# A change to a kernel

A Trainium2 kernel in Tile. Each change is traced through the code before it is run; then its result is given, and at the end why.

## The inputs

From the reference program:

~~~python
D_MODEL = 2048
BATCH = 1
SEQ = 256
DEPTH = 1
D_MIX = D_MODEL
D_FOX = D_MIX // 2
D_HGRN = D_MIX - D_FOX
FOX_HEADS = 8
FOX_HEAD_DIM = D_FOX // FOX_HEADS
HGRN_EXPAND = 128
HGRN_HEADS = D_HGRN // HGRN_EXPAND
HGRN_DV = D_HGRN // HGRN_HEADS
D_FF = 5632
CONV_WIDTH = 3
PLE_DIM = 256
Q_BLOCK = 128
CHUNK = 64
EPS = 1e-6
OFF_FOX_K = D_FOX
OFF_FOX_V = 2 * D_FOX
OFF_FOX_F = 3 * D_FOX
OFF_HG_Q = OFF_FOX_F + FOX_HEADS
OFF_HG_F = OFF_HG_Q + D_HGRN
OFF_HG_I = OFF_HG_F + D_HGRN
OFF_HG_G = OFF_HG_I + D_HGRN
N_IN = OFF_HG_G + D_HGRN
kernel_name = 'fox_hgrn2_parallel_hybrid_block'
_drawn_inputs = setup_inputs
def setup_inputs(seed: int = 0) -> dict:
    key = jax.random.key(seed)
    ks = jax.random.split(key, 20)
    f32 = jnp.float32
    def nrm(k, shape, fan_in):
        return jax.random.normal(k, shape, f32) * fan_in ** -0.5
    def gain(k, shape):
        return 1.0 + 0.01 * jax.random.normal(k, shape, f32)
    return {
        'x': jax.random.normal(ks[0], (BATCH, SEQ, D_MODEL), f32),
        'p': jax.random.normal(ks[1], (DEPTH, BATCH, SEQ, PLE_DIM), f32),
        'g_mix_pre': gain(ks[2], (DEPTH, D_MODEL)),
        'w_in': nrm(ks[3], (DEPTH, D_MODEL, N_IN), D_MODEL),
        'b_fox_f': jax.random.uniform(ks[4], (DEPTH, FOX_HEADS), f32, minval=1.0, maxval=4.0),
        'w_hgrn_lb': 0.1 * jax.random.normal(ks[5], (DEPTH, D_HGRN), f32),
        'g_hgrn_out': gain(ks[6], (DEPTH, HGRN_DV)),
        'w_out': nrm(ks[7], (DEPTH, D_MIX, D_MODEL), D_MIX),
        'g_mix_post': gain(ks[8], (DEPTH, D_MODEL)),
        'g_ffn_pre': gain(ks[9], (DEPTH, D_MODEL)),
        'w_up': nrm(ks[10], (DEPTH, D_MODEL, 2 * D_FF), D_MODEL),
        'conv_w': nrm(ks[11], (DEPTH, CONV_WIDTH, 2 * D_FF), CONV_WIDTH),
        'conv_b': 0.01 * jax.random.normal(ks[12], (DEPTH, 2 * D_FF), f32),
        'w_down': nrm(ks[13], (DEPTH, D_FF, D_MODEL), D_FF),
        'g_ffn_post': gain(ks[14], (DEPTH, D_MODEL)),
        'g_ple_in': gain(ks[15], (DEPTH, D_MODEL)),
        'w_ple_gate': nrm(ks[16], (DEPTH, D_MODEL, D_MODEL), D_MODEL),
        'w_ple_proj': nrm(ks[17], (DEPTH, PLE_DIM, D_MODEL), PLE_DIM),
        'g_ple_post': gain(ks[18], (DEPTH, D_MODEL)),
    }
def setup_inputs(seed=0):
    import zlib
    import numpy as np
    out = dict(_drawn_inputs(seed))
    spreads = {}
    factors = {'g_mix_pre': 3.495,
     'g_hgrn_out': 34.377,
     'g_mix_post': 35.768,
     'g_ffn_pre': 40.4,
     'conv_b': 41.867,
     'g_ffn_post': 184.293,
     'g_ple_in': 175.018,
     'g_ple_post': 200.0}
    for name, (base, spread) in spreads.items():
        noise = np.random.default_rng([zlib.crc32(name.encode()), seed]).standard_normal(out[name].shape)
        drawn = base * np.exp(spread * noise) if base else spread * noise
        out[name] = __import__('jax').numpy.asarray(drawn.astype(out[name].dtype))
    for name, factor in factors.items():
        out[name] = (out[name] * factor).astype(out[name].dtype)
    return out
~~~

## The kernel

This version passes the check below.

~~~python
import numpy as np
from contextlib import ExitStack
import concourse.bass as bass
import concourse.tile as tile
from concourse import mybir
from concourse._compat import with_exitstack
F32 = mybir.dt.float32
F32R = mybir.dt.float32r
I8 = mybir.dt.int8
AF = mybir.ActivationFunctionType
ALU = mybir.AluOpType
AX = mybir.AxisListType
P = 128
S = 256
D = 2048
KT = D // P
NH = 8
FF = 5632
NF = FF // P
PLE = 256
EPS = 1e-6
OFF_K = 1024
OFF_V = 2048
OFF_HQ = 3080
OFF_HF = 4104
OFF_HI = 5128
WPIECE = 1032
LEVELS = (1, 2, 4, 8, 16, 32, 64)
@with_exitstack
def block_kernel(ctx, tc, a, out):
    nc = tc.nc
    x_d = a["x"]
    w_in = a["w_in"][0]
    const = ctx.enter_context(tc.tile_pool(name="const", bufs=1))
    wp = ctx.enter_context(tc.tile_pool(name="wp", bufs=1))
    big = ctx.enter_context(tc.tile_pool(name="big", bufs=1))
    acc_p = ctx.enter_context(tc.tile_pool(name="acc", bufs=4, space=bass.MemoryType.PSUM))
    aux_p = ctx.enter_context(tc.tile_pool(name="aux", bufs=4, space=bass.MemoryType.PSUM))
    vT = const.tile([P, 57], F32, name="vT")
    nc.scalar.dma_start(vT, a["vec"])
    nc.scalar.preload_act_table_set("natural_log_exp_and_others")
    cnt = [0]
    def nm(s):
        cnt[0] += 1
        return f"{s}_{cnt[0]}"
    def acc():
        return acc_p.tile([P, 512], F32, tag="acc", name=nm("acc"))
    def aux():
        return aux_p.tile([P, 512], F32, tag="aux", name=nm("aux"))
    def f32(t):
        return t.bitcast(F32)
    def piece(src, parts=1, pool=None, bufs=3, before=None, into=None):
        k, w = src.shape[1:]
        n = k * w
        raw = wp.tile([P, WPIECE], F32, tag="raw", name=nm("raw"), bufs=4)
        pool = pool or wp
        hi, lo = into or (pool.tile([P, WPIECE], F32R, tag=h, name=nm(h), bufs=bufs) for h in ("hi", "lo"))
        for i in range(parts):
            r = slice(i * n // parts, (i + 1) * n // parts)
            ks = slice(i * k // parts, (i + 1) * k // parts)
            if before:
                before(i)
            nc.sync.dma_start(raw[:, r].rearrange("p (k c) -> p k c", c=w), src[:, ks, :])
            nc.scalar.copy(hi[:, r], raw[:, r])
            nc.vector.tensor_sub(lo[:, r], raw[:, r], f32(hi[:, r]))
        return tuple(t[:, :n].rearrange("p (k c) -> p k c", c=w) for t in (hi, lo))
    def load_late(dst, src):
        tc.keep_in_program_order(nc.sync.dma_start(dst, src))
    def mm3(ps, l, r, first, last):
        nc.tensor.matmul(ps, l[0], r[0], start=first, stop=False)
        nc.tensor.matmul(ps, l[0], r[1], start=False, stop=False)
        nc.tensor.matmul(ps, l[1], r[0], start=False, stop=last)
    def joined(dst, ps, pool, scale=None, bufs=1):
        t = pool.tile([P, S], F32, tag="half", name=nm("half"), bufs=bufs)
        nc.scalar.activation(t, ps[:, S:], AF.Copy, scale=1.0 if scale is None else scale)
        if scale is None:
            nc.vector.tensor_add(dst, ps[:, :S], t)
        else:
            nc.vector.scalar_tensor_tensor(dst, ps[:, :S], scale, t, ALU.mult, ALU.add)
    def k_tiles(w, k0, n, cols):
        return w[k0 * P : (k0 + n) * P, cols].rearrange("(k p) c -> p k c", p=P)
    def feat_tiles(w, col, act_t, pump=None, parts=1, first=None, alloc=None, nt=2):
        ps = [(alloc or acc)() for _ in range(nt)]
        g = 8 // nt
        for kk in range(KT // g):
            before = (lambda i: first(kk, i)) if first else None
            hi, lo = piece(k_tiles(w, kk * g, g, slice(col, col + nt * P)), parts, before=before)
            for k in range(g):
                kt = kk * g + k
                for n in range(nt):
                    f = slice(n * P, (n + 1) * P)
                    both = (ps[n], hi[:, k, f], act_t[2][:, kt, :])
                    cross = (ps[n][:, :S], lo[:, k, f], act_t[0][:, kt, :])
                    for o, l, r in (both, cross) if kt == 0 else (cross, both):
                        wide = r.shape[-1] > S
                        nc.tensor.matmul(o, l, r, start=kt == 0 and wide, stop=kt == KT - 1 and wide)
            if pump:
                pump()
        return ps
    def tok_chunk(w, col, act_t, kts, pump=None, lag=0, width=512, **kw):
        ps = [acc()[:, :width] for _ in range(2)]
        g = 1024 // width
        n = len(kts) // g
        pieces = []
        def part(i, t):
            tt = slice(t * P, (t + 1) * P)
            hi, lo = pieces[i]
            for k in range(g):
                kt = kts[g * i] + k
                mm3(
                    ps[t],
                    (act_t[0][:, kt, tt], act_t[1][:, kt, tt]),
                    (hi[:, k, :], lo[:, k, :]),
                    i == 0 and k == 0,
                    i == n - 1 and k == g - 1,
                )
        for i in range(n + lag):
            if i < n:
                pieces.append(piece(k_tiles(w, kts[g * i], g, slice(col, col + width)), **kw))
                part(i, 0)
            if i >= lag:
                part(i - lag, 1)
            if pump:
                pump()
        return ps
    ident = const.tile([P, P], F32, name="ident")
    nc.gpsimd.memset(ident, 0.0)
    nc.gpsimd.affine_select(
        out=ident, in_=ident, compare_op=ALU.not_equal, fill=1.0, base=0, pattern=[[-1, P]], channel_multiplier=1
    )
    ones = const.tile([P, 256], F32, name="ones")
    nc.gpsimd.memset(ones, 1.0)
    warm = aux()
    for _ in range(4):
        nc.tensor.matmul(warm[:, :S], ones[:, :P], ones, start=True, stop=True)
    mhalf = const.tile([P, 4], F32, name="mhalf")
    nc.gpsimd.memset(mhalf, -0.5)
    def rstd_of(dst, ss, n, width):
        nc.gpsimd.tensor_scalar(dst, ss, 1.0 / width, EPS, ALU.mult, ALU.add)
        nc.gpsimd.tensor_tensor(dst, dst, mhalf[:, :n], ALU.pow)
    def rstd_rows(dst, rstd):
        dg = const.tile([P, S], F32, tag="diag", name=nm("diag"))
        for t in range(2):
            nc.vector.tensor_scalar(dg[:, t * P : (t + 1) * P], ident, rstd[:, t : t + 1], None, ALU.mult)
        ps = aux()
        nc.tensor.matmul(ps[:, :S], ones[:, :P], dg, start=True, stop=True)
        nc.scalar.copy(dst, ps[:, :S])
    junk = const.tile([P, 512], F32, name="junk")
    g_mix, g_ffn, g_ple = (vT[:, i * KT : (i + 1) * KT] for i in range(3))
    g_o = vT[:, 56:57]
    def split_tile(name):
        parts = [big.tile([P, n, 2 * S], F32R, tag=tag, name=f"{name}_{tag}") for n, tag in ((12, "A"), (4, "B"))]
        class View:
            def __init__(self, c0, c1):
                self.cols = slice(c0, c1)
            def __getitem__(self, at):
                p, kt, c = at
                return parts[kt // 12][p, kt % 12, self.cols][:, c]
        return View(0, S), View(S, 2 * S), View(0, 2 * S)
    xT = split_tile("xT")
    rbc = const.tile([P, S], F32, tag="rbc", name="rbc_x")
    rst = const.tile([P, 2], F32, tag="rst", name="rst_x")
    def split_from(ps, g, hi, lo):
        nc.scalar.activation(hi, ps, AF.Copy, scale=g)
        nc.vector.scalar_tensor_tensor(lo, ps, g, f32(hi), ALU.mult, ALU.subtract)
    def rows_to_t(rows, k0, g, dst):
        for kt in (k0, k0 + 1):
            ps = aux()
            for t in range(2):
                nc.tensor.transpose(ps[:, t * P : (t + 1) * P], rows[:, t, kt * P : (kt + 1) * P], ident)
            split_from(ps[:, :S], g[:, kt : kt + 1], dst[0][:, kt, :], dst[1][:, kt, :])
    def sum_sq(dst, src):
        return nc.scalar.activation(junk[:, : src.free_size()], src, AF.Square, accum_out=dst)
    yp = ctx.enter_context(ExitStack())
    yT_pool = yp.enter_context(tc.tile_pool(name="yT", bufs=1))
    yT = tuple(yT_pool.tile([P, KT, S], F32R, name=n) for n in ("yT_hi", "yT_lo"))
    p1 = ctx.enter_context(ExitStack())
    pp = p1.enter_context(tc.tile_pool(name="p1", bufs=1))
    def scr(shape=None, name="s"):
        n = 512 if shape is None else int(np.prod(shape))
        t = pp.tile([P, 512], F32, tag="scr", name=nm(name), bufs=6)[:, :n]
        if shape is not None and len(shape) == 2:
            t = t.rearrange("p (a b) -> p a b", a=shape[0])
        return t
    def load_xt(ci, i):
        kt = ci * 2 + i
        x_ = scr((S,), name="xt")
        nc.sync.dma_start(x_, a["xT"][kt * P : (kt + 1) * P, :])
        split_from(x_, g_mix[:, kt : kt + 1], xT[0][:, kt, :], xT[1][:, kt, :])
    ssx = const.tile([P, 2, 4], F32, name="ssx")
    xrow = [pp.tile([P, 2, 1024], F32, tag=t, name=f"x_{t}") for t in ("v_h", "v_f")]
    def load_x(ci, i):
        t, c = divmod(ci, 4)
        x_ = xrow[t].rearrange("p a b -> p (a b)")[:, c * 512 : (c + 1) * 512]
        nc.sync.dma_start(x_, x_d[t * P : (t + 1) * P, c * 512 : (c + 1) * 512])
        sum_sq(ssx[:, t, c : c + 1], x_)
    def stats_x():
        sst = const.tile([P, 2], F32, tag="sst", name="sst_x")
        nc.vector.tensor_reduce(sst, ssx, axis=AX.X, op=ALU.add)
        rstd_of(rst, sst, 2, D)
        rstd_rows(rbc, rst)
    rst_x = rst
    masks = pp.tile([P, 1024], I8, name="masks")
    dmask = masks[:, 768:]
    keep = pp.tile([P, 512], F32, name="keep")
    nc.gpsimd.memset(keep, 1.0)
    nc.gpsimd.memset(keep.rearrange("p (n c) -> p n c", c=64)[:, :, 0:1], 0.0)
    tri = pp.tile([P, P], F32, name="tri")
    nc.gpsimd.affine_select(
        out=tri, in_=ones[:, :P], compare_op=ALU.is_ge, fill=0.0, base=0, pattern=[[1, P]], channel_multiplier=-1
    )
    lb = pp.tile([P, NH], F32, name="lb")
    oml = pp.tile([P, NH], F32, name="oml")
    wl = vT[:, 48:56]
    lbt = pp.tile([P, 3, NH], F32, name="lbt")
    nc.vector.tensor_sub(lbt[:, 0, :], wl, wl)
    nc.scalar.activation(lbt[:, 0, :], lbt[:, 0, :], AF.Exp)
    nc.vector.reciprocal(lbt[:, 1, :], lbt[:, 0, :])
    nc.vector.tensor_mul(lbt[:, 2, :], lbt[:, 0, :], lbt[:, 1, :])
    nc.vector.tensor_sub(lb, lbt[:, 2, :], lbt[:, 2, :])
    nc.vector.tensor_scalar(oml, lb, -1.0, 1.0, ALU.mult, ALU.add)
    sc = [pp.tile([P, 4, P], F32, name=f"sc{i}") for i in range(4)]
    for i in range(4):
        nc.gpsimd.memset(sc[i], 0.0)
    chk = [pp.tile([P, 4, 64], F32, name=f"chk{i}") for i in range(2)]
    for i in range(2):
        nc.gpsimd.memset(chk[i], 0.0)
    off = [pp.tile([P, 2, P], F32, name=f"off{i}") for i in range(4)]
    cb = pp.tile([P, NH, 3, P], F32, name="cb")
    c_tok = pp.tile([P, 2, NH], F32, name="c_tok")
    bfb = pp.tile([P, NH], F32, name="bfb")
    def pair_tile(tag, name, bufs):
        return pp.tile([P, 2, S], F32, tag=tag, name=nm(name), bufs=bufs)
    side = []
    quota = [0.0, 1.2]
    def pump():
        quota[0] += quota[1]
        n = int(quota[0])
        quota[0] -= n
        while n and side:
            try:
                next(side[0])
                n -= 1
            except StopIteration:
                side.pop(0)
    def log_sigmoid(dst, f, n):
        na = scr((n,), "na")
        nc.vector.scalar_tensor_tensor(na, f, -1.0, f, ALU.mult, ALU.min)
        nc.scalar.activation(na, na, AF.Exp)
        ln = scr((n,), "ln")
        nc.scalar.activation(ln, na, AF.Ln, bias=ones[:, 0:1])
        nc.vector.scalar_tensor_tensor(dst, f, 0.0, ln, ALU.min, ALU.subtract)
        return ln
    def hgrn_scores(pr, F, Q):
        fl = lambda t: t.rearrange("p h t -> p (h t)")
        Ff = fl(F)
        ls = scr(name="ls")
        L = log_sigmoid(ls, Ff, 512)
        xm = scr(name="xm")
        nc.vector.tensor_scalar(xm, Ff, -43.0, None, ALU.max)
        nc.scalar.activation(xm, xm, AF.Exp, scale=-1.0)
        yield
        for h in range(2):
            hs = slice(h * S, (h + 1) * S)
            nc.scalar.activation(
                xm[:, hs], xm[:, hs], AF.Ln, bias=ones[:, 0:1], scale=lb[:, 2 * pr + h : 2 * pr + h + 1]
            )
        nc.vector.tensor_add(ls, ls, xm)
        K = pair_tile("K", "K", 3)
        kx = scr(name="kx")
        nc.vector.scalar_tensor_tensor(kx, Ff, 0.0, L, ALU.max, ALU.add)
        nc.scalar.activation(fl(K), kx, AF.Exp, scale=-1.0)
        yield
        for h in range(2):
            nc.vector.tensor_scalar(K[:, h, :], K[:, h, :], oml[:, 2 * pr + h : 2 * pr + h + 1], None, ALU.mult)
        cum = pair_tile("cum", "cum", 3)
        nc.vector.tensor_tensor_scan(fl(cum), keep, ls, 0.0, ALU.mult, ALU.add)
        yield
        scf = sc[pr]
        ch = chk[pr % 2]
        chunks = [(2 * h + b, h, b * P, o) for h in range(2) for b in range(2) for o in (0, 64)]
        ps = aux()
        for i, h, b, o in chunks:
            ts = slice(b + o, b + o + 64)
            nc.tensor.matmul(ps[o : o + 64, i * 64 : (i + 1) * 64], K[:, h, ts], Q[:, h, ts], start=True, stop=True)
        nc.vector.copy_predicated(ch.rearrange("p a t -> p (a t)"), dmask, ps[:, :256])
        yield
        half = lambda t, B: fl(t).rearrange("p (n w b) -> p n w b", w=2, b=B)
        D64 = None
        for li, B in enumerate(LEVELS):
            nn = 512 // (2 * B)
            c4 = half(cum, B)
            Dt = scr(name="D")
            D4 = Dt.rearrange("p (n w b) -> p n w b", w=2, b=B)
            W = pair_tile("W", "W", 2)
            W4 = half(W, B)
            QK = pair_tile("QK", "QK", 2)
            QK4 = half(QK, B)
            if B < 64:
                r = c4[:, :, 0, B - 1 : B].to_broadcast([P, nn, 2 * B])
                nc.vector.tensor_sub(
                    Dt.rearrange("p (n c) -> p n c", c=2 * B), fl(cum).rearrange("p (n c) -> p n c", c=2 * B), r
                )
                nc.scalar.activation(W4[:, :, 1, :], D4[:, :, 1, :], AF.Exp)
            else:
                r = c4[:, :, 0, B - 1 : B].to_broadcast([P, nn, B])
                nc.vector.tensor_sub(D4[:, :, 0, :], c4[:, :, 0, :], r)
                nc.scalar.activation(W4[:, :, 1, :], c4[:, :, 1, :], AF.Exp)
                D64 = Dt
            nc.scalar.activation(W4[:, :, 0, :], D4[:, :, 0, :], AF.Exp, scale=-1.0)
            nc.vector.tensor_mul(QK4[:, :, 1, :], W4[:, :, 1, :], half(Q, B)[:, :, 1, :])
            nc.vector.tensor_mul(QK4[:, :, 0, :], W4[:, :, 0, :], half(K, B)[:, :, 0, :])
            yield
            ps = aux()
            if B < 64:
                for i, h, b, o in chunks:
                    blk = QK[:, h, b + o : b + o + 64]
                    nc.tensor.matmul(
                        ps[o : o + 64, i * 32 : (i + 1) * 32],
                        blk,
                        blk.rearrange("p (n w b) -> p n w b", w=2, b=B)[:, :, 1, :],
                        start=True,
                        stop=True,
                    )
                nc.vector.copy_predicated(
                    ch.rearrange("p a t -> p (a t)").rearrange("p (n w b) -> p n w b", w=2, b=B)[:, :, 1, :],
                    masks[:, li * P : (li + 1) * P].rearrange("p (n b) -> p n b", b=B),
                    ps[:, :P].rearrange("p (n b) -> p n b", b=B),
                )
            else:
                for o in (0, 64):
                    nc.gpsimd.tensor_copy(scf[o : o + 64, :, o : o + 64], ch[o : o + 64, :, :])
                for i in range(4):
                    blk = QK[:, i // 2, (i % 2) * P : (i % 2 + 1) * P]
                    nc.tensor.matmul(ps[:64, i * 64 : (i + 1) * 64], blk[:, :64], blk[:, 64:], start=True, stop=True)
                nc.scalar.copy(scf[:64, :, 64:], ps[:64, :256].rearrange("p (i t) -> p i t", i=4))
            yield
        c4 = cum.rearrange("p h (c t) -> p h c t", t=64)
        D4 = D64.rearrange("p (h c t) -> p h c t", h=2, t=64)
        Dt = scr(name="D128")
        E4 = Dt.rearrange("p (h c t) -> p h c t", h=2, t=64)
        l1 = c4[:, :, 1, 63:64].to_broadcast([P, 2, 64])
        l2 = c4[:, :, 2, 63:64].to_broadcast([P, 2, 64])
        nc.vector.tensor_sub(E4[:, :, 0, :], D4[:, :, 0, :], l1)
        nc.vector.tensor_sub(E4[:, :, 1, :], c4[:, :, 1, :], l1)
        nc.vector.tensor_add(E4[:, :, 3, :], c4[:, :, 3, :], l2)
        W = pair_tile("W", "W", 2)
        W4 = W.rearrange("p h (c t) -> p h c t", t=64)
        QK = pair_tile("QK", "QK", 2)
        E3 = Dt.rearrange("p (h t) -> p h t", h=2)
        nc.scalar.activation(W[:, :, :P], E3[:, :, :P], AF.Exp, scale=-1.0)
        nc.scalar.activation(W4[:, :, 2, :], c4[:, :, 2, :], AF.Exp)
        nc.scalar.activation(W4[:, :, 3, :], E4[:, :, 3, :], AF.Exp)
        nc.vector.tensor_mul(QK[:, :, :P], W[:, :, :P], K[:, :, :P])
        nc.vector.tensor_mul(QK[:, :, P:], W[:, :, P:], Q[:, :, P:])
        yield
        ps = aux()
        for h in range(2):
            nc.tensor.matmul(ps[:, h * P : (h + 1) * P], QK[:, h, :P], QK[:, h, P:], start=True, stop=True)
        nc.scalar.copy(off[pr].rearrange("p h t -> p (h t)"), ps[:, :256])
        yield
    def hgrn_out(pr, sg):
        ps = aux()
        for h in range(2):
            fs = slice((2 * pr + h) * P, (2 * pr + h + 1) * P)
            o0 = ps[:, 2 * h * P : (2 * h + 1) * P]
            o1 = ps[:, (2 * h + 1) * P : (2 * h + 2) * P]
            nc.tensor.matmul(o0, sc[pr][:, 2 * h, :], v_h[:, 0, fs], start=True, stop=True)
            nc.tensor.matmul(o1, off[pr][:, h, :], v_h[:, 0, fs], start=True, stop=False)
            nc.tensor.matmul(o1, sc[pr][:, 2 * h + 1, :], v_h[:, 1, fs], start=False, stop=True)
        so = pp.tile([P, 4], F32, tag="so", name=nm("so"), bufs=2)
        for i in range(4):
            sum_sq(so[:, i : i + 1], ps[:, i * P : (i + 1) * P])
        ro = pp.tile([P, 4], F32, tag="ro", name=nm("ro"), bufs=2)
        rstd_of(ro, so, 4, P)
        yield
        y = scr((4, P), "y")
        for h in range(2):
            fs = slice((2 * pr + h) * P, (2 * pr + h + 1) * P)
            for b in range(2):
                i = 2 * h + b
                nc.vector.scalar_tensor_tensor(
                    y[:, i, :], ps[:, i * P : (i + 1) * P], ro[:, i : i + 1], sg[:, b, fs], ALU.mult, ALU.mult
                )
        yield
        pt = aux()
        for i in range(4):
            nc.tensor.transpose(pt[:, i * P : (i + 1) * P], y[:, i, :], ident)
        k0 = NH + 2 * pr
        split_from(
            pt.rearrange("p (k t) -> p k t", k=2), g_o, yT[0][:, k0 : k0 + 2, :], yT[1][:, k0 : k0 + 2, :]
        )
        yield
    def fox_gates(fa):
        f2 = fa.rearrange("p t h -> p (t h)")
        ls = scr((2, NH), "lsf")
        log_sigmoid(ls.rearrange("p t h -> p (t h)"), f2, 2 * NH)
        ps = aux()
        nc.tensor.matmul(ps[:, :NH], tri, ls[:, 0, :], start=True, stop=True)
        nc.tensor.matmul(ps[:, NH : 2 * NH], ones[:, :P], ls[:, 0, :], start=True, stop=False)
        nc.tensor.matmul(ps[:, NH : 2 * NH], tri, ls[:, 1, :], start=False, stop=True)
        nc.vector.tensor_copy(c_tok.rearrange("p t h -> p (t h)"), ps[:, : 2 * NH])
        yield
        pt = aux()
        for t in range(2):
            nc.tensor.transpose(pt[:NH, t * P : (t + 1) * P], c_tok[:, t, :], ident)
        cT = scr((S,), "cT")
        nc.vector.tensor_copy(cT[:NH, :], pt[:NH, :S])
        flat = pp.tile([1, NH, S], F32, tag="sg", name="cflat")
        nc.scalar.dma_start(flat, cT[:NH, :])
        for h in range(NH):
            nc.gpsimd.partition_broadcast(cb[:, h, 1:3, :].rearrange("p a t -> p (a t)"), flat[:, h, :])
        for s_, d_ in ((1, 0), (2, 2)):
            nc.gpsimd.affine_select(
                out=cb[:, :, d_, :], in_=cb[:, :, s_, :], compare_op=ALU.is_ge, fill=1e30, base=0,
                pattern=[[0, NH], [-1, P]], channel_multiplier=1,
            )
        yield
    def fox_head(h, QT, KTt):
        ps = aux()
        nc.tensor.matmul(ps[:, :P], QT[:, :P], KTt[:, :P], start=True, stop=True)
        nc.tensor.matmul(ps[:, P : 3 * P], QT[:, P:], KTt, start=True, stop=True)
        L = scr((3 * P,), "L")
        cbh = cb[:, h, :, :].rearrange("p a t -> p (a t)")
        rng = (slice(0, P), slice(P, 3 * P))
        nmx = pp.tile([P, 2], F32, tag="nmx", name=nm("nmx"), bufs=4)
        for t in range(2):
            nc.vector.scalar_tensor_tensor(
                L[:, rng[t]], ps[:, rng[t]], c_tok[:, t, h : h + 1], cbh[:, rng[t]], ALU.add, ALU.subtract
            )
        yield
        rs = pp.tile([P, 2], F32, tag="rs", name=nm("rs"), bufs=4)
        for t in range(2):
            nc.vector.tensor_reduce(nmx[:, t : t + 1], L[:, rng[t]], axis=AX.X, op=ALU.max, negate=True)
            nc.scalar.activation(L[:, rng[t]], L[:, rng[t]], AF.Exp, bias=nmx[:, t : t + 1], accum_out=rs[:, t : t + 1])
        nc.vector.reciprocal(rs, rs)
        for t in range(2):
            nc.vector.tensor_scalar(L[:, rng[t]], L[:, rng[t]], rs[:, t : t + 1], None, ALU.mult)
        yield
        pt = aux()
        for i in range(3):
            nc.tensor.transpose(pt[:, i * P : (i + 1) * P], L[:, i * P : (i + 1) * P], ident)
        PT = scr((3 * P,), "PT")
        nc.scalar.copy(PT, pt[:, : 3 * P])
        po = aux()
        fs = slice(h * P, (h + 1) * P)
        nc.tensor.matmul(po[:, :P], v_f[:, 0, fs], PT[:, :P], start=True, stop=True)
        nc.tensor.matmul(po[:, P:S], v_f[:, 0, fs], PT[:, P : 2 * P], start=True, stop=False)
        nc.tensor.matmul(po[:, P:S], v_f[:, 1, fs], PT[:, 2 * P :], start=False, stop=True)
        nc.scalar.copy(yT[0][:, h, :], po[:, :S])
        nc.vector.tensor_sub(yT[1][:, h, :], po[:, :S], f32(yT[0][:, h, :]))
        yield
    def by_rows(dst):
        for n in range(2):
            nc.gpsimd.tensor_mul(dst[:, n, :], dst[:, n, :], rbc)
    def drain_feat(dst, ps, scale=None, rows=True):
        for n in range(2):
            joined(dst[:, n, :], ps[n], pp, scale)
        if rows:
            by_rows(dst)
    fps = feat_tiles(w_in, OFF_HF, xT, None, 2, load_xt, aux, nt=4)
    Fs = [pair_tile("F", "F", 2) for _ in range(2)]
    for i in range(2):
        drain_feat(Fs[i], fps[2 * i : 2 * i + 2], rows=False)
    qps = feat_tiles(w_in, OFF_HQ, xT, None, 1, load_x, nt=4)
    stats_x()
    for i in range(2):
        half, mt = slice(i * 512, (i + 1) * 512), scr(name="mt")
        nc.scalar.dma_start(mt, a["masks"][:, half])
        nc.gpsimd.tensor_copy(masks[:, half], mt)
    nc.scalar.dma_start(bfb, a["b_fox_f"].broadcast_to([P, NH]))
    for i in range(2):
        by_rows(Fs[i])
        Q = pair_tile("Q", "Q", 3)
        drain_feat(Q, qps[2 * i : 2 * i + 2])
        side.append(hgrn_scores(i, Fs[i], Q))
    for pr in range(2, 4):
        F = pair_tile("F", "F", 2)
        drain_feat(F, feat_tiles(w_in, OFF_HF + pr * 256, xT, pump))
        Q = pair_tile("Q", "Q", 3)
        drain_feat(Q, feat_tiles(w_in, OFF_HQ + pr * 256, xT, pump))
        side.append(hgrn_scores(pr, F, Q))
    v_h = pp.tile([P, 2, 1024], F32, tag="v_h", name="v_h")
    for c in range(2):
        ps = tok_chunk(w_in, OFF_HI + c * 512, xT, list(range(KT)), pump)
        for t in range(2):
            nc.scalar.activation(v_h[:, t, c * 512 : (c + 1) * 512], ps[t], AF.Copy, scale=rst_x[:, t : t + 1])
    fps = [[acc() for _ in range(2)] for _ in range(2)] + [[aux() for _ in range(2)]]
    for kt in range(KT):
        hi, lo = (t[:, 0, :] for t in piece(k_tiles(w_in, kt, 1, slice(OFF_V, OFF_V + 1032))))
        for c in range(3):
            cs = slice(c * 344, (c + 1) * 344)
            for t in range(2):
                tt = slice(t * P, (t + 1) * P)
                mm3(
                    fps[c][t][:, :344], (xT[0][:, kt, tt], xT[1][:, kt, tt]), (hi[:, cs], lo[:, cs]),
                    kt == 0, kt == KT - 1,
                )
        pump()
    v_f = pp.tile([P, 2, 1024], F32, tag="v_f", name="v_f")
    fa = pp.tile([P, 2, NH], F32, name="fa")
    for c in range(3):
        w = 344 if c < 2 else 336
        for t in range(2):
            nc.scalar.activation(
                v_f[:, t, c * 344 : c * 344 + w], fps[c][t][:, :w], AF.Copy, scale=rst_x[:, t : t + 1]
            )
            if c == 2:
                nc.vector.scalar_tensor_tensor(
                    fa[:, t, :], fps[c][t][:, 336:344], rst_x[:, t : t + 1], bfb, ALU.mult, ALU.add
                )
    side.append(fox_gates(fa))
    sg = pp.tile([P, 2, 1024], F32, tag="sg", name="sg")
    for c in range(2):
        ps = tok_chunk(w_in, OFF_HI + 1024 + c * 512, xT, list(range(KT)), pump)
        for t in range(2):
            nc.scalar.activation(sg[:, t, c * 512 : (c + 1) * 512], ps[t], AF.Silu, scale=rst_x[:, t : t + 1])
    for pr in range(4):
        side.append(hgrn_out(pr, sg))
    for pr in range(4):
        QT = pair_tile("Q", "QT", 3)
        drain_feat(QT, feat_tiles(w_in, pr * 256, xT, pump), float(P) ** -0.5)
        KTt = pair_tile("K", "KT", 3)
        drain_feat(KTt, feat_tiles(w_in, OFF_K + pr * 256, xT, pump))
        for h in range(2):
            side.append(fox_head(2 * pr + h, QT[:, h, :], KTt[:, h, :]))
    while side:
        pump()
    p1.close()
    hp = ctx.enter_context(tc.tile_pool(name="hp", bufs=1, side="right"))
    hres = hp.tile([P, 2, D], F32, name="hres")
    pT = tuple(hp.tile([P, 2, S], F32R, name=n) for n in ("pT_hi", "pT_lo"))
    e01 = hp.tile([P, 2, 1024], F32, name="e01")
    p2 = ctx.enter_context(ExitStack())
    p2p = p2.enter_context(tc.tile_pool(name="p2", bufs=1))
    pin = p2p.tile([P, 2, S], F32, name="pin")
    def split_p():
        tc.keep_in_program_order(nc.scalar.copy(pT[0], pin))
        tc.keep_in_program_order(nc.vector.tensor_sub(pT[1], pin, f32(pT[0])))
    def e_piece(c, **kw):
        return piece(k_tiles(a["w_ple_proj"][0], 0, 2, slice(c * 512, (c + 1) * 512)), **kw)
    def e_chunk(w):
        ps = [acc(), acc()]
        for t in range(2):
            tt = slice(t * P, (t + 1) * P)
            for k in range(2):
                mm3(ps[t], (pT[0][:, k, tt], pT[1][:, k, tt]), (w[0][:, k, :], w[1][:, k, :]), k == 0, k == 1)
        return ps
    def chunked_post(w, act_t, kts, gname, gb, mg, ss, c_e, e_kw, load):
        eps, ew = [], []
        for c in range(4):
            cs = slice(c * 512, (c + 1) * 512)
            if c == 3:
                ew = [e_piece(c_e + i, **e_kw[i]) for i in range(2)]
            ps = tok_chunk(w, c * 512, act_t, kts)
            if c == 0:
                load_late(gb, a[gname].broadcast_to([P, D]))
            if c in load:
                load[c]()
            if c == 3:
                eps.append(e_chunk(ew[0]))
            for t in range(2):
                sum_sq(ss[:, t, c : c + 1], ps[t])
                nc.vector.tensor_mul(mg[:, t, cs], ps[t], gb[:, cs])
        eps.append(e_chunk(ew[1]))
        return eps
    pin_order = tc.keep_in_program_order
    def e_drain(ps, c, dst):
        for t in range(2):
            pin_order(nc.scalar.copy(dst[:, t, c * 512 : (c + 1) * 512], ps[t]))
    def residual(mg, ss, g, dst, name, eps, e_dst, r_out):
        e_drain(eps[0], 0, e_dst)
        st = const.tile([P, 2], F32, tag="sst", name=nm("sst"))
        nc.vector.tensor_reduce(st, ss, axis=AX.X, op=ALU.add)
        r = const.tile([P, 2], F32, tag="rst2", name=nm("rst2"))
        rstd_of(r, st, 2, D)
        ss2 = const.tile([P, 2, 4], F32, tag="ss2", name=nm("ss2"))
        def add(c):
            cs = slice(c * 512, (c + 1) * 512)
            for t in range(2):
                pin_order(
                    nc.vector.scalar_tensor_tensor(
                        hres[:, t, cs], mg[:, t, cs], r[:, t : t + 1], hres[:, t, cs], ALU.mult, ALU.add
                    )
                )
        def squares(i):
            c, t = divmod(i, 2)
            pin_order(sum_sq(ss2[:, t, c : c + 1], hres[:, t, c * 512 : (c + 1) * 512]))
        add(0)
        add(1)
        rows_to_t(hres, 0, g, dst)
        e_drain(eps[1], 1, e_dst)
        rows_to_t(hres, 2, g, dst)
        add(2)
        add(3)
        for k0 in range(4, KT, 2):
            yield
            rows_to_t(hres, k0, g, dst)
            if k0 > 4:
                squares(k0 // 2 - 3)
        yield
        squares(5)
        squares(6)
        squares(7)
        st = const.tile([P, 2], F32, tag="sst", name=nm("sst"))
        nc.vector.tensor_reduce(st, ss2, axis=AX.X, op=ALU.add)
        rstd_of(r_out, st, 2, D)
    mg = p2p.tile([P, 2, D], F32, name="mg")
    gb = p2p.tile([P, D], F32, name="gb1")
    ss = const.tile([P, 2, 4], F32, tag="ss", name="ss_mix")
    kts = list(range(NH, KT)) + list(range(NH))
    load = {
        0: lambda: load_late(pin, k_tiles(a["pT"], 0, 2, slice(0, S))),
        1: lambda: load_late(hres[:, 0, :], x_d[:P, :]),
        2: lambda: (load_late(hres[:, 1, :], x_d[P:, :]), split_p()),
    }
    eps = chunked_post(a["w_out"][0], yT, kts, "g_mix_post", gb, mg, ss, 0, [dict(pool=p2p, bufs=2)] * 2, load)
    hT = split_tile("h1T")
    rst = const.tile([P, 2], F32, tag="rst", name="rst_h1")
    h1_steps = residual(mg, ss, g_ffn, hT, "h1", eps, e01, rst)
    next(h1_steps)
    p2.close()
    yp.close()
    p3 = ctx.enter_context(ExitStack())
    p3p = p3.enter_context(tc.tile_pool(name="p3", bufs=1))
    cv = p3p.tile([P, 4, 88], F32, name="cv")
    nc.scalar.dma_start(cv, a["conv"])
    act = tuple(p3p.tile([P, NF, S], F32R, name=n) for n in ("act_hi", "act_lo"))
    p3x = ctx.enter_context(ExitStack())
    p3s = p3x.enter_context(tc.tile_pool(name="p3s", bufs=1))
    def conv(ps, j):
        u = p3s.tile([P, S], F32, tag="u", name=nm("u"), bufs=2)
        joined(u, ps, p3s, bufs=2)
        nc.gpsimd.tensor_mul(u, u, rbc1)
        c = p3s.tile([P, S], F32, tag="c", name=nm("c"), bufs=3)
        nc.scalar.activation(c, u, AF.Identity, scale=cv[:, 2, j : j + 1], bias=cv[:, 3, j : j + 1])
        nc.vector.scalar_tensor_tensor(c[:, 1:], u[:, : S - 1], cv[:, 1, j : j + 1], c[:, 1:], ALU.mult, ALU.add)
        nc.vector.scalar_tensor_tensor(c[:, 2:], u[:, : S - 2], cv[:, 0, j : j + 1], c[:, 2:], ALU.mult, ALU.add)
        return c
    w_up = a["w_up"][0]
    def gate_tile(ps, j, s_):
        nc.scalar.activation(s_, conv(ps, j), AF.Silu)
    def up_tile(ps, j, s_):
        c = conv(ps, NF + j)
        nc.vector.tensor_mul(c, c, s_)
        nc.scalar.copy(act[0][:, j, :], c)
        nc.vector.tensor_sub(act[1][:, j, :], c, f32(act[0][:, j, :]))
    rbc1 = const.tile([P, S], F32, tag="rbc", name="rbc_h1")
    def h1_step(last):
        next(h1_steps, None)
        if last:
            rstd_rows(rbc1, rst)
    todo = [(h1_step, (i == 6,)) for i in range(7)]
    def pump3():
        if todo:
            f, args = todo.pop(0)
            f(*args)
    for gr in range(NF // 4):
        js = range(4 * gr, 4 * gr + 4)
        gates = [p3s.tile([P, S], F32, tag="sgate", name=nm("sgate"), bufs=5) for _ in js]
        for f, col, alloc in ((gate_tile, 0, acc), (up_tile, FF, aux)):
            ps = feat_tiles(w_up, col + gr * 512, hT, pump3, alloc=alloc, nt=4)
            todo += [(f, (ps[n], j, gates[n])) for n, j in enumerate(js)]
    while todo:
        pump3()
    p3x.close()
    p4x = ctx.enter_context(ExitStack())
    p4p = p4x.enter_context(tc.tile_pool(name="p4", bufs=1))
    fgb = big.tile([P, 3, D], F32, tag="A", name="fgb")
    fg, gb2 = fgb[:, :2, :], fgb[:, 2, :]
    eb = big.tile([P, 2, 1024], F32R, tag="B", name="eb")
    e_kw = [dict(pool=p4p, bufs=1), dict(into=(eb[:, 0, :], eb[:, 1, :]))]
    ss = const.tile([P, 2, 4], F32, tag="ss", name="ss_ff")
    eps = chunked_post(a["w_down"][0], act, list(range(NF)), "g_ffn_post", gb2, fg, ss, 2, e_kw, {})
    p4x.close()
    p3.close()
    p5 = ctx.enter_context(tc.tile_pool(name="p5", bufs=1))
    h2T = tuple(p5.tile([P, KT, S], F32R, name=n) for n in ("h2T_hi", "h2T_lo"))
    e23 = p5.tile([P, 2, 1024], F32, name="e23")
    rst3 = const.tile([P, 2], F32, tag="rst", name="rst_h2")
    h2_steps = residual(fg, ss, g_ple, h2T, "h2", eps, e23, rst3)
    next(h2_steps)
    gb3 = p5.tile([P, D], F32, name="gb3")
    ss = const.tile([P, 2, 5], F32, name="ss_ple")
    cols = ((0, 512), (512, 512), (1024, 512), (1536, 256), (1792, 256))
    e_at = lambda t, c, w: (e01 if c < 1024 else e23)[:, t, c % 1024 : c % 1024 + w]
    for i, (c, w) in enumerate(cols):
        kw = dict(lag=4, pool=p5, bufs=5) if i == 4 else {}
        ps = tok_chunk(a["w_ple_gate"][0], c, h2T, list(range(KT)), lambda: next(h2_steps, None), width=w, **kw)
        if i == 0:
            load_late(gb3, a["g_ple_post"].broadcast_to([P, D]))
        for t in range(2):
            e = e_at(t, c, w)
            gt = p5.tile([P, 512], F32, tag="gt", name=nm("gt"), bufs=2)[:, :w]
            nc.scalar.activation(gt, ps[t], AF.Sigmoid, scale=rst3[:, t : t + 1])
            nc.vector.tensor_mul(gt, e, gt)
            sum_sq(ss[:, t, i : i + 1], gt)
            nc.vector.tensor_mul(e, gt, gb3[:, c : c + w])
    for t in range(2):
        st = const.tile([P, 1], F32, tag="st5", name=nm("st5"), bufs=2)
        nc.vector.tensor_reduce(st, ss[:, t, :], axis=AX.X, op=ALU.add)
        r = const.tile([P, 1], F32, tag="rst5", name=nm("rst5"), bufs=2)
        rstd_of(r, st, 1, D)
        for c in range(0, D, 512):
            cs = slice(c, c + 512)
            e = e_at(t, c, 512)
            nc.vector.scalar_tensor_tensor(e, e, r, hres[:, t, cs], ALU.mult, ALU.add)
            nc.sync.dma_start(out[t * P : (t + 1) * P, cs], e)
_WEIGHTS = ("w_in", "w_out", "w_up", "w_down", "w_ple_gate", "w_ple_proj")
_ROWS = ("b_fox_f", "g_mix_post", "g_ffn_post", "g_ple_post")
def chunk_masks():
    s_ = np.arange(P)[:, None] % 64
    t_ = np.arange(64)[None, :]
    cols = []
    for B in LEVELS[:6]:
        m = (s_ // (2 * B) == t_ // (2 * B)) & (s_ % (2 * B) < B)
        cols.append(np.tile(m[:, t_[0] % (2 * B) >= B], (1, 4)))
    cols.append(np.tile(s_ == t_, (1, 4)))
    return np.concatenate(cols, axis=1).astype(np.float32)
def layouts(inputs):
    f = {n: np.asarray(inputs[n]) for n in inputs}
    cols = lambda v: v.reshape(-1, P).T
    arrays = {n: f[n] for n in _WEIGHTS + _ROWS}
    arrays["x"] = f["x"][0]
    arrays["xT"] = f["x"][0].T
    arrays["pT"] = f["p"][0, 0].T
    arrays["vec"] = np.concatenate(
        [cols(f[n][0]) for n in ("g_mix_pre", "g_ffn_pre", "g_ple_in", "w_hgrn_lb", "g_hgrn_out")], axis=1
    )
    taps = [f["conv_w"][0, 0], f["conv_w"][0, 1], f["conv_w"][0, 2], f["conv_b"][0]]
    arrays["conv"] = np.stack([cols(v) for v in taps], axis=1)
    arrays["masks"] = chunk_masks()
    return {n: np.ascontiguousarray(v) for n, v in arrays.items()}
def build(arrays):
    import concourse.bacc as _bacc
    nc = _bacc.Bacc("TRN2", target_bir_lowering=False, num_devices=1)
    aps = {n: nc.dram_tensor(f"in_{n}_dram", v.shape, F32, kind="ExternalInput").ap() for n, v in arrays.items()}
    out = nc.dram_tensor("out_0_dram", (1, S, D), F32, kind="ExternalOutput").ap()
    with tile.TileContext(nc) as tc:
        block_kernel(tc, aps, out[0])
    return nc
def kernel(**inputs):
    from concourse.bass_utils import run_bass_kernel_spmd as _run
    arrays = layouts(inputs)
    nc = build(arrays)
    r = _run(nc, [{f"in_{n}_dram": v for n, v in arrays.items()}], core_ids=[0])
    return r.results[0]["out_0_dram"]
~~~

## The check

Each version is built for the chip and then run in the instruction-level simulator with its race detector on. The run must end, and the outputs must be finite and agree with the reference within bounds. A version can fail by a data race, a semaphore race, a deadlock, NaN or inf, wrong values, a read of memory that it has not written, or a refusal by the build. The simulator fills memory that was never written with NaN and refuses most reads of bytes that still belong to an earlier tile. Tile gives a tile its slot at its first write; tiles of one tag take their slots in the order in which the code first writes them, while other ready work may be reordered; a deadlock over slots is found when the kernel is built.

## Change 1, to the kernel above

~~~diff
--- before.py
+++ after.py
@@ -138,12 +138,14 @@
     def rstd_of(dst, ss, n, width):
         nc.gpsimd.tensor_scalar(dst, ss, 1.0 / width, EPS, ALU.mult, ALU.add)
         nc.gpsimd.tensor_tensor(dst, dst, mhalf[:, :n], ALU.pow)
-    def rstd_rows(dst, rstd):
+    def rstd_diag(rstd):
         dg = const.tile([P, S], F32, tag="diag", name=nm("diag"))
         for t in range(2):
             nc.vector.tensor_scalar(dg[:, t * P : (t + 1) * P], ident, rstd[:, t : t + 1], None, ALU.mult)
+        return dg
+    def rstd_bcast(dst, dg):
         ps = aux()
-        nc.tensor.matmul(ps[:, :S], ones[:, :P], dg, start=True, stop=True)
+        tc.keep_in_program_order(nc.tensor.matmul(ps[:, :S], ones[:, :P], dg, start=True, stop=True))
         nc.scalar.copy(dst, ps[:, :S])
     junk = const.tile([P, 512], F32, name="junk")
     g_mix, g_ffn, g_ple = (vT[:, i * KT : (i + 1) * KT] for i in range(3))
@@ -198,7 +200,7 @@
         sst = const.tile([P, 2], F32, tag="sst", name="sst_x")
         nc.vector.tensor_reduce(sst, ssx, axis=AX.X, op=ALU.add)
         rstd_of(rst, sst, 2, D)
-        rstd_rows(rbc, rst)
+        rstd_bcast(rbc, rstd_diag(rst))
     rst_x = rst
     masks = pp.tile([P, 1024], I8, name="masks")
     dmask = masks[:, 768:]
@@ -226,13 +228,14 @@
     for i in range(2):
         nc.gpsimd.memset(chk[i], 0.0)
     off = [pp.tile([P, 2, P], F32, name=f"off{i}") for i in range(4)]
-    cb = pp.tile([P, NH, 3, P], F32, name="cb")
+    lev = pp.tile([P, 6, 2, S], F32, tag="cb", name="lev")
     c_tok = pp.tile([P, 2, NH], F32, name="c_tok")
     bfb = pp.tile([P, NH], F32, name="bfb")
     def pair_tile(tag, name, bufs):
         return pp.tile([P, 2, S], F32, tag=tag, name=nm(name), bufs=bufs)
     side = []
-    quota = [0.0, 1.2]
+    cbs = []
+    quota = [0.0, 1.0]
     def pump():
         quota[0] += quota[1]
         n = int(quota[0])
@@ -279,62 +282,80 @@
         scf = sc[pr]
         ch = chk[pr % 2]
         chunks = [(2 * h + b, h, b * P, o) for h in range(2) for b in range(2) for o in (0, 64)]
-        ps = aux()
-        for i, h, b, o in chunks:
-            ts = slice(b + o, b + o + 64)
-            nc.tensor.matmul(ps[o : o + 64, i * 64 : (i + 1) * 64], K[:, h, ts], Q[:, h, ts], start=True, stop=True)
-        nc.vector.copy_predicated(ch.rearrange("p a t -> p (a t)"), dmask, ps[:, :256])
-        yield
         half = lambda t, B: fl(t).rearrange("p (n w b) -> p n w b", w=2, b=B)
-        D64 = None
-        for li, B in enumerate(LEVELS):
+        def operands(li):
+            B = LEVELS[li]
             nn = 512 // (2 * B)
             c4 = half(cum, B)
             Dt = scr(name="D")
             D4 = Dt.rearrange("p (n w b) -> p n w b", w=2, b=B)
             W = pair_tile("W", "W", 2)
             W4 = half(W, B)
-            QK = pair_tile("QK", "QK", 2)
-            QK4 = half(QK, B)
             if B < 64:
+                QK = lev[:, li, :, :]
                 r = c4[:, :, 0, B - 1 : B].to_broadcast([P, nn, 2 * B])
                 nc.vector.tensor_sub(
                     Dt.rearrange("p (n c) -> p n c", c=2 * B), fl(cum).rearrange("p (n c) -> p n c", c=2 * B), r
                 )
                 nc.scalar.activation(W4[:, :, 1, :], D4[:, :, 1, :], AF.Exp)
             else:
+                QK = pair_tile("QK", "QK", 2)
                 r = c4[:, :, 0, B - 1 : B].to_broadcast([P, nn, B])
                 nc.vector.tensor_sub(D4[:, :, 0, :], c4[:, :, 0, :], r)
                 nc.scalar.activation(W4[:, :, 1, :], c4[:, :, 1, :], AF.Exp)
-                D64 = Dt
             nc.scalar.activation(W4[:, :, 0, :], D4[:, :, 0, :], AF.Exp, scale=-1.0)
+            QK4 = half(QK, B)
             nc.vector.tensor_mul(QK4[:, :, 1, :], W4[:, :, 1, :], half(Q, B)[:, :, 1, :])
             nc.vector.tensor_mul(QK4[:, :, 0, :], W4[:, :, 0, :], half(K, B)[:, :, 0, :])
-            yield
+            return QK, Dt
+        def products(lis):
             ps = aux()
-            if B < 64:
+            for n, li in enumerate(lis):
+                QK, B = lev[:, li, :, :], LEVELS[li]
                 for i, h, b, o in chunks:
                     blk = QK[:, h, b + o : b + o + 64]
                     nc.tensor.matmul(
-                        ps[o : o + 64, i * 32 : (i + 1) * 32],
+                        ps[o : o + 64, n * P + i * 32 : n * P + (i + 1) * 32],
                         blk,
                         blk.rearrange("p (n w b) -> p n w b", w=2, b=B)[:, :, 1, :],
                         start=True,
                         stop=True,
                     )
+            return ps
+        def take(lis, ps):
+            for n, li in enumerate(lis):
+                B = LEVELS[li]
                 nc.vector.copy_predicated(
                     ch.rearrange("p a t -> p (a t)").rearrange("p (n w b) -> p n w b", w=2, b=B)[:, :, 1, :],
                     masks[:, li * P : (li + 1) * P].rearrange("p (n b) -> p n b", b=B),
-                    ps[:, :P].rearrange("p (n b) -> p n b", b=B),
+                    ps[:, n * P : (n + 1) * P].rearrange("p (n b) -> p n b", b=B),
                 )
-            else:
-                for o in (0, 64):
-                    nc.gpsimd.tensor_copy(scf[o : o + 64, :, o : o + 64], ch[o : o + 64, :, :])
-                for i in range(4):
-                    blk = QK[:, i // 2, (i % 2) * P : (i % 2 + 1) * P]
-                    nc.tensor.matmul(ps[:64, i * 64 : (i + 1) * 64], blk[:, :64], blk[:, 64:], start=True, stop=True)
-                nc.scalar.copy(scf[:64, :, 64:], ps[:64, :256].rearrange("p (i t) -> p i t", i=4))
+        for li in range(3):
+            operands(li)
             yield
+        dg = aux()
+        for i, h, b, o in chunks:
+            ts = slice(b + o, b + o + 64)
+            nc.tensor.matmul(dg[o : o + 64, i * 64 : (i + 1) * 64], K[:, h, ts], Q[:, h, ts], start=True, stop=True)
+        ps = products(range(3))
+        nc.vector.copy_predicated(ch.rearrange("p a t -> p (a t)"), dmask, dg[:, :256])
+        take(range(3), ps)
+        yield
+        for li in range(3, 6):
+            operands(li)
+            yield
+        QK, D64 = operands(6)
+        yield
+        ps = products(range(3, 6))
+        p64 = aux()
+        for i in range(4):
+            blk = QK[:, i // 2, (i % 2) * P : (i % 2 + 1) * P]
+            nc.tensor.matmul(p64[:64, i * 64 : (i + 1) * 64], blk[:, :64], blk[:, 64:], start=True, stop=True)
+        take(range(3, 6), ps)
+        for o in (0, 64):
+            nc.gpsimd.tensor_copy(scf[o : o + 64, :, o : o + 64], ch[o : o + 64, :, :])
+        nc.scalar.copy(scf[:64, :, 64:], p64[:64, :256].rearrange("p (i t) -> p i t", i=4))
+        yield
         c4 = cum.rearrange("p h (c t) -> p h c t", t=64)
         D4 = D64.rearrange("p (h c t) -> p h c t", h=2, t=64)
         Dt = scr(name="D128")
@@ -392,6 +413,8 @@
         )
         yield
     def fox_gates(fa):
+        cb = pp.tile([P, NH, 3, P], F32, tag="cb", name="cb")
+        cbs.append(cb)
         f2 = fa.rearrange("p t h -> p (t h)")
         ls = scr((2, NH), "lsf")
         log_sigmoid(ls.rearrange("p t h -> p (t h)"), f2, 2 * NH)
@@ -421,7 +444,7 @@
         nc.tensor.matmul(ps[:, :P], QT[:, :P], KTt[:, :P], start=True, stop=True)
         nc.tensor.matmul(ps[:, P : 3 * P], QT[:, P:], KTt, start=True, stop=True)
         L = scr((3 * P,), "L")
-        cbh = cb[:, h, :, :].rearrange("p a t -> p (a t)")
+        cbh = cbs[0][:, h, :, :].rearrange("p a t -> p (a t)")
         rng = (slice(0, P), slice(P, 3 * P))
         nmx = pp.tile([P, 2], F32, tag="nmx", name=nm("nmx"), bufs=4)
         for t in range(2):
@@ -601,6 +624,7 @@
         yield
         squares(5)
         squares(6)
+        yield
         squares(7)
         st = const.tile([P, 2], F32, tag="sst", name=nm("sst"))
         nc.vector.tensor_reduce(st, ss2, axis=AX.X, op=ALU.add)
@@ -646,11 +670,10 @@
         nc.scalar.copy(act[0][:, j, :], c)
         nc.vector.tensor_sub(act[1][:, j, :], c, f32(act[0][:, j, :]))
     rbc1 = const.tile([P, S], F32, tag="rbc", name="rbc_h1")
-    def h1_step(last):
-        next(h1_steps, None)
-        if last:
-            rstd_rows(rbc1, rst)
-    todo = [(h1_step, (i == 6,)) for i in range(7)]
+    h1_diag = []
+    todo = [(next, (h1_steps, None))] * 8
+    todo.append((lambda: h1_diag.append(rstd_diag(rst)), ()))
+    todo.append((lambda: rstd_bcast(rbc1, h1_diag[0]), ()))
     def pump3():
         if todo:
             f, args = todo.pop(0)
~~~

### Trace

1. The hunks in order.
 - `rstd_rows` is split into `rstd_diag` (tag `diag`, const, one slot) and `rstd_bcast` (one `aux()` bank, a matmul under `tc.keep_in_program_order`, a copy into `rbc`).
 - `stats_x` calls both halves.
 - `lev` [P,6,2,256] takes tag `cb` in `pp`; the early `cb` is dropped; `cbs` is added; quota goes from 1.2 to 1.0.
 - `hgrn_scores`: levels 0–5 write `lev`, products share an `aux` bank by threes, the diagonal product moves, and level 6 uses `p64`.
 - `fox_gates` allocates `cb` under tag `cb`; `fox_head` reads `cbs[0]`.
 - `residual` gains a `yield` before `squares(7)`.
 - `todo` becomes eight `next` calls, then `rstd_diag`, then `rstd_bcast`.

2. `stats_x`. The `aux` tag has four slots. `fps = feat_tiles(..., load_xt, aux, nt=4)` takes all four, and both `drain_feat(..., rows=False)` calls are traced before `stats_x`. Those drains need only `half` and `F`, not `rbc`, so banks come free. The Q product uses `acc`. The pinned matmul has only the F and Q products and the warm-up before it on TensorE. This use closes at `joined(dst[:, n, :], ps[n], pp, scale)`.

3. Tag `cb`, one slot. `lev` is 6·2·256·4 = 12288 bytes per partition; `cb` is 8·3·128·4 = 12288. Does `cb` get written while a score step still reads `lev`? `side` is consumed from its front, and `fox_gates` is appended after all four `hgrn_scores`. Its first write of `cb` is the `partition_broadcast`, traced after the last `products`. The slot wait is therefore on readers earlier in the code. `cbs.append(cb)` runs at the first step of `fox_gates`, before any `fox_head` step, so `cbs[0]` exists. Closed.

4. Score products. The triple writes columns n·128 + i·32, with n = 0..2 and i = 0..3, so 0..383 of 512. Levels 0–2 are written by `operands(0..2)` before `products(range(3))`, and levels 3–5 before the second call. Each column and 64-partition half is written once with `start=True`, and nothing accumulates, so clearing written-bits in the bank destroys no data. The masked copies act on disjoint positions of `ch`; the diagonal mask is taken first and all are taken before `gpsimd.tensor_copy(scf...)`. GpSimd reads `ch` in SBUF only. `p64` is read by ScalarE. `D64` now comes from `operands(6)`. Only the tile `Dt` of level 6 lives into the next step: two `scr` tiles, of six slots. Closed.

5. Pump counts in the mixer. A score generator now yields 3 + 3 + 1 + 3 + 1 + 1 + 1 + 1 = 14 times, against 20. With nt=2 there are four pumps per product. F2 is drained after 4 pumps, by which time the F0 reads (through `kx`, step 2) are traced. Q3 is drained after 16 pumps, and the last read of Q0 is in step 13. F3 is drained after 12 pumps, before generator 1 reads F1. Does that wait cycle? At 1.2 the count was 14 of 20 steps, so the order was the same; generator 1's first two steps need `scr`, `K` and F1, none of which waits on F3, so that work is ready and frees the slot. No cycle here.

6. `residual`, h1. The opening `next(h1_steps)` stops at k0 = 4. Call 1 transposes 4,5; calls 2..6 transpose 6..15 with squares 0..4; call 7 does squares 5 and 6 and stops at the new `yield`; call 8 does square 7, the reduction and `rstd_of`. Eight calls match `* 8`. `hT` tiles 4,5 are first multiplied at kk = 2, after two pumps, so the operands are written first. In phase 5 the same generator is advanced by `lambda: next(h2_steps, None)` with width 512: eight pumps per chunk finish it within chunk 0, and `rst3` is first used after that chunk. Closed.

7. Where `rstd_bcast` falls. In the FFN loop `nt=4`, so g = 2 and `feat_tiles` pumps KT//g = 8 times. For gr = 0:
 - the gate product, `alloc=acc`: pumps 1..8 consume the eight `next` entries;
 - `todo` is then diag, bcast, gate 0..3;
 - the up product, `alloc=aux`: at kk = 0 its matmuls first-write `ps[0..3]`, four `aux` tiles; pump 9 runs `rstd_diag`;
 - kk = 1 multiplies again; pump 10 runs `rstd_bcast`, whose `ps = aux()` is a fifth `aux` tile.

 Previously seven entries put the broadcast at pump 7, inside the gate product, which holds `acc` and leaves `aux` free.

8. Can the fifth tile get a slot? `aux_p` has `bufs=4`, and the four live tiles are the up accumulators, first written earlier in the code. The tag's order puts them ahead of the broadcast. One must be released, meaning its last matmul (kt = 15) and its reader must be scheduled. The reader is `joined(u, ps, p3s, bufs=2)` in `conv`, called from `up_tile`. That line does not itself read `rbc1`; could it run early and free a bank?

9. Follow `u`. Its tag has `bufs=2` and is first written in the order gate 0, gate 1, gate 2, gate 3, up 0. Gate 0 and gate 1 take both slots. Each is then held for `nc.gpsimd.tensor_mul(u, u, rbc1)` and the taps after it. `rbc1` is written only by `nc.scalar.copy(dst, ps[:, :S])` of the broadcast. So gate 2 cannot get its `u`, up 0 comes later still, and no up bank is read to its end. The cycle is: broadcast matmul → `aux` slot of an up tile → up 0's `u` → gate 0's release of `u` → `rbc1` → broadcast matmul.

10. Could reordering escape it? Other ready work may move, but first writes of the `aux` tag and the `u` tag keep code order, and no fifth bank exists: PSUM has eight, four in `acc` and four in `aux`. The `acc` tiles cannot stand in for another tag. The pin adds a second obstruction if it holds later TensorE work behind the matmul: the up product's kk = 2..7 would wait too. The finding does not depend on that.

11. Remaining places. `rstd_diag` reads `rst` in SBUF on VectorE, written by call 8; its one `diag` slot was freed by the `stats_x` matmul. Both are legal and ordered.

12. Weighing. The mixer rewrite closes on data, slots and order. The moved broadcast asks for a fifth `aux` bank while the up product owns all four, and those four cannot be drained without `rbc1`. This holds on every schedule and is found over slots as the kernel is built. The forecast is a deadlock.

Verdict before the run: it deadlocks (chance of passing: 3 in 100).

### Result

The version deadlocked.

~~~text
DeadlockException: Deadlock detected!
Tile u_847_4945 (needed by I-4948, InstTensorTensor from kernel.py::77) is waiting for a slot of tag 'u' of pool 'p3s' (bufs=2); all of that tag's slots are held by u_835_4881, u_841_4913.
Tile aux_831_4856 (needed by I-4857, InstMatmult from kernel.py::148) is waiting for a slot of tag 'aux' of pool 'aux' (bufs=4); all of that tag's slots are held by aux_820_4805, aux_821_4806, aux_822_4807, aux_823_4808.
Tile half_874_5062 (needed by I-5063, InstActivation from kernel.py::75) is waiting for a slot of tag 'half' of pool 'p3s' (bufs=2); all of that tag's slots are held by half_848_4946, half_854_4978.
Tile acc_868_5037 (needed by I-5049, InstMatmult from kernel.py::96) is waiting for a slot of tag 'acc' of pool 'acc' (bufs=4); all of that tag's slots are held by acc_781_4555, acc_782_4556, acc_866_5035, acc_867_5036.
Tile hi_889_5142 (needed by I-5145, InstTensorCopy from kernel.py::64) is waiting for a slot of tag 'hi' of pool 'wp' (bufs=3); all of that tag's slots are held by hi_871_5040, hi_877_5074, hi_883_5108.
Tile raw_903_5241 (needed by I-5244, InstDMACopy from kernel.py::63) is waiting for a slot of tag 'raw' of pool 'wp' (bufs=4); all of that tag's slots are held by raw_888_5141, raw_894_5175, raw_897_5197, raw_900_5219.
If the tiles on a line above must be live at the same time, raise bufs= for their tag or give some of them another tag.
  line 768, in kernel: nc = build(arrays)
  line 762, in build: with tile.TileContext(nc) as tc:
~~~

## Trying a fix

Steps 7 to 9 found it: aux_831_4856, the broadcast's bank, waits behind up accumulators aux_820_4805 to aux_823_4808, while u_847_4945 waits for u_835_4881 and u_841_4913, which need rbc1. The bank must be first written before the up product; pump 8 is the last such place.

~~~diff
--- before.py
+++ after.py
@@ -671,8 +671,8 @@
         nc.vector.tensor_sub(act[1][:, j, :], c, f32(act[0][:, j, :]))
     rbc1 = const.tile([P, S], F32, tag="rbc", name="rbc_h1")
-    h1_diag = []
-    todo = [(next, (h1_steps, None))] * 8
-    todo.append((lambda: h1_diag.append(rstd_diag(rst)), ()))
-    todo.append((lambda: rstd_bcast(rbc1, h1_diag[0]), ()))
+    def h1_tail():
+        next(h1_steps, None)
+        rstd_bcast(rbc1, rstd_diag(rst))
+    todo = [(next, (h1_steps, None))] * 7 + [(h1_tail, ())]
     def pump3():
         if todo:
~~~

Seven `next` entries and `h1_tail` fill the gate product's eight pumps. The broadcast then takes `aux` before the up tiles, and its diagonal and copy need only earlier work. Gate 0 again falls at pump 9, as in the passing kernel, which left pump 8 idle. The pin now follows all gate matmuls, which need no `rbc1`. The remaining risk is a fault in the mixer rewrite that the build stop hid; its slots and data recount clean. Chance of passing: 88 in 100.

The patched version passed the check.

The run confirms that the patch cures the fault for the check; the patched version was not run on a chip. It keeps the added `yield` and the pin, but gives up separate pumps for the last `next`, the diagonal and the broadcast. "The bank must be first written before the up product" is too strong. That holds for an `aux` bank while the rest of the code stays as printed, slot counts and the order of the gate and up tiles included; one from `acc`, which gates 0 and 1 free without `rbc1`, is another place to mend, not run.

## Why change 1 failed

The rule is that `aux` has four slots and its first writes keep code order, so while four earlier tiles hold them a later tile waits for the release of one, and the build deadlocks if that release needs the later tile's own result, here `rbc1`. It comes from the code and the stated check.

Before the change the list had seven entries ahead of the gate tiles. The broadcast fell at pump 7, inside the gate product, which accumulates in `acc` and leaves `aux` free.

On a chip. The build stops while the instructions are being ordered, so no program exists and nothing reaches a chip.

The trace in hindsight. Step 7 decided it, by counting the pumps against ten entries. Steps 8 and 9 closed the cycle through `u`, which the message confirms. Recounted, these hold: 14 score steps against 20, 12288 bytes each for `lev` and `cb`, eight `next` calls, broadcast at pump 10.

Step 10's remark that the pin "adds a second obstruction if it holds later TensorE work" rests on a guess about the builder. The message speaks against it: acc_866 and acc_867, numbered after aux_831, already hold `acc` slots, which matmuls traced after the broadcast first write. The finding does not need it.

The mixer steps closed on code; the patched version keeps those lines, and passed.

To carry over. When a deferred-work list grows or shifts in a pumped loop, count pumps per product and find which product each entry lands in. Then check that an entry taking a slot of a tag does not land where that product's live tiles fill the tag and can be drained only through that entry's result.
